# A change to a kernel

A Trainium2 kernel in raw Bass. Each change is traced through the code before it is run; then its result is given, and at the end why.

## The inputs

From the reference program:

~~~python
D_MODEL = 1024
BATCH = 1
SEQ = 128
DEPTH = 2
DEC_BATCH = 1
DEC_SEQ = 512
PAST_LEN = 128
GRID_W = 64
N_EVEN = (DEPTH + 1) // 2
N_ODD = DEPTH // 2
CHUNK = 128
Q_BLOCK = 128
EPS = 1e-6
RET_HEADS = 8
RET_DK = 64
RET_DV = 128
RET_Q = RET_HEADS * RET_DK
RET_V = RET_HEADS * RET_DV
SSM_D_INNER = 1024
SSM_HEADDIM = 64
SSM_HEADS = SSM_D_INNER // SSM_HEADDIM
SSM_GROUPS = 4
SSM_RATIO = SSM_HEADS // SSM_GROUPS
SSM_STATE = 128
SSM_XBC = SSM_D_INNER + 2 * SSM_GROUPS * SSM_STATE
HYB_IN = 2 * RET_Q + 2 * RET_V + SSM_D_INNER + SSM_XBC + SSM_HEADS
HYB_MIX = RET_V + SSM_D_INNER
ATT_HEADS = 16
ATT_KV_HEADS = 4
ATT_RATIO = ATT_HEADS // ATT_KV_HEADS
ATT_HD = 64
ATT_QKV = (ATT_HEADS + 2 * ATT_KV_HEADS) * ATT_HD
ROT_FREQS = ATT_HD // 4
ROPE_BASE = 10000.0
FFN_HIDDEN = 2816
kernel_name = 'hybrid_retention_ssd_gqa_prefix_dit_step'
~~~

The reference program's inputs, by name, type and shape:

~~~text
x_prompt: float32 [1, 128, 1024]
x_sample: float32 [1, 512, 1024]
state_ret: float32 [1, 1, 2, 8, 64, 128]
state_ssm: float32 [1, 1, 2, 16, 128, 64]
cache_attn_k: float32 [1, 1, 128, 4, 64]
cache_attn_v: float32 [1, 1, 128, 4, 64]
c: float32 [1, 1024]
c_ctx: float32 [1024]
w_mod: float32 [2, 1024, 6144]
b_mod: float32 [2, 6144]
norm_mix: float32 [2, 1024]
norm_ffn: float32 [2, 1024]
ffn_w_up: float32 [2, 1024, 5632]
ffn_conv_w: float32 [2, 3, 5632]
ffn_conv_b: float32 [2, 5632]
ffn_w_down: float32 [2, 2816, 1024]
hyb_w_in: float32 [1, 1024, 6160]
hyb_w_out: float32 [1, 2048, 1024]
ret_log_decay: float32 [1, 2, 8]
ret_gn_gain: float32 [1, 1024]
ssm_conv_w: float32 [1, 3, 2048]
ssm_conv_b: float32 [1, 2048]
ssm_a_log: float32 [1, 2, 16]
ssm_dt_bias: float32 [1, 2, 16]
ssm_d: float32 [1, 2, 16]
ssm_norm_gain: float32 [1, 1024]
attn_w_qkv: float32 [1, 1024, 1536]
attn_q_gain: float32 [1, 64]
attn_k_gain: float32 [1, 64]
attn_w_o: float32 [1, 1024, 1024]
~~~

## The kernel

This version passes the check below. Parts that the changes do not touch are left out, as marked.

~~~python
import concourse.bass as bass
from concourse import mybir
from contextlib import ExitStack
D_MODEL, SEQ, DEC, PAST = 1024, 128, 512, 128
KT = D_MODEL // 128
FFN = 2816
FT = FFN // 128
PARTS = [8, 7, 7]
FIRST = [0, 8, 15]
NCH = 5
TOK = 644
HALF = TOK // 2
COL = [0, 130, 258, 386, 514]
PROMPT, SAMPLE = (0, 128), (130, 642)
EMPTY = (128, 642)
RH, RDK, RDV = 8, 64, 128
SH, SG, SR, SN, SP_ = 16, 4, 4, 128, 64
AH, AG, AR, AD = 16, 4, 4, 64
EPS = 1e-6
UNIT = 1024
RAW = 4
C_ID, C_TRIF, C_TRIB, C_NEGF, C_NEGB, C_IJF, C_IJB, C_ONES, C_ID2 = [128 * n for n in range(9)]
C_COMB = C_ID2 + 64
C_SIGN = C_COMB + 2
C_RPOS = C_SIGN + 1
C_EPS = C_RPOS + 4
C_ALL = C_EPS + 1
# ... lines 28 to 58 left out
def build(nc, a, o, upto=None):
    F32, F32R = mybir.dt.float32, mybir.dt.float32r
    ACT, ALU, AX = mybir.ActivationFunctionType, mybir.AluOpType, mybir.AxisListType
    ds = bass.ds
    ADD, SUB, MUL, MAX, MIN = ALU.add, ALU.subtract, ALU.mult, ALU.max, ALU.min
    class Stage:
        pass
    stages, order = {}, []
    def stage(name, K, M, src, fm=True):
        s = Stage()
        s.name, s.K, s.M, s.src, s.fm = name, K, M, src, fm
        s.u0 = sum(t.M for t in order)
        s.f0 = sum(t.M for t in order if t.fm)
# ... lines 72 to 88 stand in the diff
            stage(f"dn{l}{n}", K, 8, a["ffn_down"][l][:, :, first * 128:(first + K) * 128])
    ffn_stages(0)
    stage("qkv", KT, 12, a["qkv"])
    stage("wo", KT, 8, a["attn_o"])
# ... lines 93 to 105 stand in the diff
        def S(name):
            if name not in sems:
                sems[name] = ctx.enter_context(nc.semaphore(name))
            return sems[name]
        def sb(name, shape, dt=F32):
            return ctx.enter_context(nc.sbuf_tensor(name, shape, dt))
        cst = sb("cst", [128, C_ALL])
        ident = cst[:, C_ID:C_ID + 128]
        tri = [cst[:, C_TRIF:C_TRIF + 128], cst[:, C_TRIB:C_TRIB + 128]]
        ones = cst[:, C_ONES:C_ONES + 128]
        eps = cst[:, C_EPS:C_EPS + 1]
        x = sb("x", [128, KT, TOK])
# ... lines 118 to 125 stand in the diff
        gains = sb("gains", [128, 2, 2, KT, 2])
        ssmgain, gngain = sb("ssmgain", [128, KT]), sb("gngain", [128, KT])
        fconv, sconv = sb("fconv", [128, 2, 2 * FT, 4]), sb("sconv", [128, 16, 4])
# ... lines 129 to 135 stand in the diff
        dtp = sb("dtp", [128, 3])
        lrow, lpair = sb("lrow", [128, 16]), sb("lpair", [128, 2, 4])
        drow, dsum = sb("drow", [128, 2, SH]), sb("dsum", [128, SH])
        qkgain = sb("qkgain", [128, 2, 64])
        H_BYTES = 2 * KT * TOK * 4
        h_hi, h_lo = sb("h_hi", [128, KT, TOK], F32R), sb("h_lo", [128, KT, TOK], F32R)
# ... lines 142 to 157 left out
        A = Region(A0, A_BYTES)
        zT = A("zT", [128, KT, TOK])
# ... lines 160 to 178 left out
        A = Region(mark, A0 + A_BYTES - mark)
# ... lines 180 to 193 left out
        A = Region(A0, A_BYTES)
# ... lines 195 to 207 left out
        A = Region(A0, A_BYTES)
        hid_hi, hid_lo = A("hid_hi", [128, 8, TOK], F32R), A("hid_lo", [128, 8, TOK], F32R)
        ps = ctx.enter_context(nc.psum_tensor("ps", [128, 8, 512], F32))
        def pj(f):
            return ps[:, 2 * (f % 2):2 * (f % 2) + 2, 0:HALF]
        flat = ps[:, :, :].rearrange("p b c -> p (b c)")
        TP = flat[:, 2048:2048 + 640].rearrange("p (c t) -> p c t", c=NCH)
        B6, B7 = flat[:, 3072:3584], flat[:, 3584:4096]
        def two(ap):
            return ap.rearrange("p (h c) -> p h c", h=2)
        def tile(t, k):
            return t[:, ds(k, 1), :].rearrange("p a c -> p (a c)")
        def chunk(c):
            return slice(COL[c], COL[c] + 128)
# ... lines 222 to 228 stand in the diff
                n = 0
            if n:
                for r in range(step * peel):
                    body(r, 0)
                with eng.Fori(peel, n) as j:
                    for r in range(step):
                        body(r, j)
            for r in range(step * n, s.M):
# ... lines 237 to 264 stand in the diff
            for k in range(s.K):
                if ready:
                    pe.wait_ge(S(ready[0]), ready[1] + k + 1)
# ... lines 268 to 274 stand in the diff
            eng.wait_ge(S("pe_unit"), s.u0 + r + 1 + step * j)
        def tp_read(s, r):
            return S(f"pj_read{(s.f0 + r) % 2}")
# ... lines 278 to 280 left out
                    eng.wait_ge(S(f"pj_read{q}"), (f + 1 - q) // 2)
        def tp_free(pe, t):
            pe.wait_ge(S("tp_read"), t)
# ... lines 284 to 334 stand in the diff
                act.wait_ge(*ready)
            if n >= 2:
                act.wait_ge(S("sq_add"), n - 1)
            act.activation(sq[:, k % 2, :], src_k, ACT.Square).then_inc(S("sq"), 1)
        def dve_add_square(dve, name, k):
# ... lines 340 to 342 left out
                dve.wait_ge(S("sq_add"), n)
            if k == 0:
# ... lines 345 to 400 stand in the diff
            c = s.c0 + r
            if c >= 2:
                act.wait_ge(S("cv_done"), c - 1 + 4 * j)
            act.activation(two(u_sb[:, r % 2, :]), pj(s.f0 + r), ACT.Copy).then_inc(S("cv_u"), 1)
            act.activation(two(t_sb[:, r % 2, :]), pj(s.f0 + r), ACT.Identity, bias=cw[:, r + 4 * j, 3:4] if isinstance(j, int) else cw[:, ds(r + 4 * j, 1), 3],
                           scale=cw[:, r + 4 * j, 1:2] if isinstance(j, int) else cw[:, ds(r + 4 * j, 1), 1]).then_inc(tp_read(s, r), 1)
        def dve_conv(dve, s, r, j, cw):
# ... lines 408 to 410 left out
            dve.wait_ge(tp_read(s, r), f // 2 + 1 + 2 * j)
            dve.scalar_tensor_tensor(t_sb[:, p, 1:TOK], u_sb[:, p, 0:TOK - 1], w(0), t_sb[:, p, 1:TOK],
                                     MUL, ADD).then_inc(S("cv_mid"), 1)
            dve.wait_ge(S("cv_mid"), c + 1 + 4 * j)
            dve.scalar_tensor_tensor(t_sb[:, p, 0:TOK - 1], u_sb[:, p, 1:TOK], w(2), t_sb[:, p, 0:TOK - 1],
                                     MUL, ADD).then_inc(S("cv_done"), 1)
# ... lines 417 to 432 left out
            dve.tensor_copy(dst, TP).then_inc(S("tp_read"), 1)
        PIECES = [(0, 0, 0, 128, 0), (1, 0, 130, HALF, 130), (1, 1, 0, 320, HALF)]
        def dve_residual(dve, s, r, gate):
            evac_wait(dve, s, r, 0)
            out = pj(s.f0 + r)
            for g, hh, a0, a1, c0 in PIECES:
                xs_ = x[:, r, c0:c0 + a1 - a0]
                ins = dve.scalar_tensor_tensor(xs_, out[:, hh, a0:a1], gate(r, g), xs_, MUL, ADD)
# ... lines 441 to 448 left out
        def dve_out_stage(dve, s, gate, norm=None):
# ... lines 450 to 469 left out
        def act_up(act, s, l):
            cw = fconv[:, l, 2 * FIRST[s.part]:2 * (FIRST[s.part] + PARTS[s.part]), :]
            def body(r, j):
# ... lines 473 to 476 left out
                if r % 2:
                    act.wait_ge(S("cv_done"), s.c0 + r + 4 * j)
                    act.activation(t_sb[:, 0, :], t_sb[:, 0, :], ACT.Silu).then_inc(S("hid_silu"), 1)
                    act.wait_ge(S("hid_mul"), p + 1 + 2 * j)
                    act.activation(tile(hid_hi, r // 2 + 2 * j), hf2[:, 0, :], ACT.Copy).then_inc(S("hid_hi"), 1)
            for_units(act, s, body)
        def dve_up(dve, s, l):
            cw = fconv[:, l, 2 * FIRST[s.part]:2 * (FIRST[s.part] + PARTS[s.part]), :]
            def body(r, j):
                dve_split(dve, s.u0 + r + 2, j)
                dve_conv(dve, s, r, j, cw)
                if r % 2:
                    p = s.p0 + r // 2
                    dve.wait_ge(S("hid_silu"), p + 1 + 2 * j)
                    dve.wait_ge(S("cv_done"), s.c0 + r + 1 + 4 * j)
                    dve.tensor_tensor(hf2[:, 0, :], t_sb[:, 0, :], t_sb[:, 1, :], MUL).then_inc(S("hid_mul"), 1)
                    dve.wait_ge(S("hid_hi"), p + 1 + 2 * j)
                    dve.tensor_tensor(tile(hid_lo, r // 2 + 2 * j), hf2[:, 0, :],
                                      tile(hid_hi, r // 2 + 2 * j).bitcast(F32), SUB).then_inc(S("hid_ready"), 1)
            for_units(dve, s, body)
        for l in range(2):
# ... lines 498 to 515 stand in the diff
            dve.tensor_tensor(dtp[:, 2:3], dtp[:, 1:2], cst[:, C_SIGN:C_SIGN + 1], MUL).then_inc(S("set"), 1)
            dve.tensor_tensor(dsum[:, :], drow[:, 0, :], drow[:, 1, :], ADD).then_inc(S("set"), 1)
        def act_dt(act):
            s = stages["dt"]
            evac_wait(act, s, 0, 0)
            act_split(act, s.u0 + 2)
            act.wait_ge(S("ld_small"), 16 * N_SMALL)
            act.activation(two(da1[:, :]), pj(s.f0), ACT.Identity, bias=dtp[:, 0:1]).then_inc(tp_read(s, 0), 1)
            act.wait_ge(S("da"), 1)
            act.activation(da2[:, :], da2[:, :], ACT.Exp).then_inc(S("da_e"), 1)
            act.wait_ge(S("da_e"), 1)
            act.activation(sT[:, 0, :], da2[:, :], ACT.Ln, bias=1.0).then_inc(S("da_e"), 1)
        def dve_dt(dve):
# ... lines 529 to 531 left out
            def step(ins):
                n[0] += 1
                ins.then_inc(S("da"), 1)
                dve.wait_ge(S("da"), n[0])
            dve.wait_ge(tp_read(s, 0), s.f0 // 2 + 1)
            step(dve.scalar_tensor_tensor(da2[:, :], da1[:, :], -1.0, da1[:, :], MUL, MIN))
            step(dve.tensor_scalar(da1[:, :], da1[:, :], 0.0, None, MAX))
            dve.wait_ge(S("da_e"), 2)
            step(dve.tensor_scalar(sT[:, 1, :], da2[:, :], 1.0, None, ADD))
# ... lines 541 to 547 stand in the diff
            xs_, bc, z = stages["xs"], stages["bc"], stages["z"]
            for r in range(2):
                pe_unit(pe, xs_, r, 0, 2, H)
# ... lines 551 to 563 left out
        def act_ssd_in(act):
            for name in ("xs", "bc"):
                s = stages[name]
                for r in range(8):
                    c = s.c0 + r
                    evac_wait(act, s, r, 0)
# ... lines 570 to 614 left out
        def act_cum(act):
            act.wait_ge(S("cum"), 1)
            all_read(act, stages["z"].f0 + 8)
            act.activation(ecum[:, :, :], B6[:, 0:320].rearrange("p (c h) -> p c h", c=NCH), ACT.Exp).then_inc(S("cum_e"), 1)
            act.activation(etot[:, :, :], B7[:, 0:320].rearrange("p (c h) -> p c h", c=NCH), ACT.Exp).then_inc(S("cum_e"), 1)
# ... lines 620 to 622 left out
            act.activation(cum_r[0:64, :, :], TP[0:64, :, :], ACT.Copy).then_inc(S("cum_e"), 1)
        def dve_cum(dve):
            dve_T(dve, "da", 0, daTM[:, :, :])
            dve.wait_ge(S("cum_e"), 2)
            dve.tensor_copy(wdt[:, :, :], B7[:, 0:320].rearrange("p (c h) -> p c h", c=NCH)).then_inc(S("cum_c"), 1)
            dve.wait_ge(S("cum_c"), 1)
            dve.tensor_tensor(wdt[:, :, :], wdt[:, :, :], B6[:, 0:320].rearrange("p (c h) -> p c h", c=NCH),
                              SUB).then_inc(S("cum_d"), 1)
            dve.wait_ge(S("cum_e"), 4)
            dve.tensor_tensor(wdt[:, :, :], wdt[:, :, :], daTM[:, :, 0:64], MUL).then_inc(S("cum_d"), 1)
            dve.tensor_tensor(cum_r[64:128, :, :], TP[0:64, :, :], cum_r[0:64, :, :].bitcast(F32), SUB).then_inc(S("tp_read"), 1)
        INTO = {(0, 2): 0, (0, 3): 1, (0, 4): 2, (1, 3): 3, (1, 2): 4, (1, 1): 5}
        KV = [(0, 0), (1, 0), (0, 1), (0, 2), (0, 3), (1, 4), (1, 3), (1, 2)]
        def pe_ssd(pe):
            t0 = tp_base["ssd"]
            all_read(pe, stages["z"].f0 + 8)
# ... lines 639 to 645 stand in the diff
                flat_ = flat[:, 1024 * d:1024 * d + 640].rearrange("p (c t) -> p c t", c=NCH)
                sel = id2_r[:, ds(4 * g + row, 1)].to_broadcast([128, 128])
                nsel = nid2_r[:, ds(4 * g + row, 1)].to_broadcast([128, 128])
# ... lines 649 to 655 left out
            def group(g):
# ... lines 657 to 660 left out
                last.then_inc(S("tp_full"), 1)
                for d in range(2):
                    D(g, 0, d)
                for r in range(SR):
# ... lines 665 to 670 left out
                    for n, (d, c) in enumerate(KV):
                        last = pe.matmul(B6[:, n * 64:(n + 1) * 64], bTM[:, c, ds(g * 128, 128)], xv[:, r % 2, 2 + d, c, :],
                                         start=True, stop=True)
# ... lines 674 to 679 stand in the diff
                                             start=(d == 0), stop=(d == 1))
                    last.then_inc(S("ssd_y"), 1)
# ... lines 682 to 689 left out
                    if r % 2:
# ... lines 691 to 695 left out
                        last.then_inc(S("tp_full"), 1)
            for g in range(SG):
                group(g)
        def act_ssd(act):
            t0, f0 = tp_base["ssd"], tpf_base["ssd"]
# ... lines 701 to 711 left out
        def dve_ssd(dve):
            t0, f0 = tp_base["ssd"], tpf_base["ssd"]
            dve.wait_ge(S("ld_s0"), 16)
            dve.wait_ge(S("cum_d"), 2)
            with dve.Fori(0, SG) as g:
                for r in range(SR):
# ... lines 718 to 731 left out
                    for k in range(3):
                        for d in range(2):
# ... lines 734 to 738 left out
                            ins = dve.scalar_tensor_tensor(
# ... lines 740 to 749 left out
                    for d in range(2):
                        ins = dve.tensor_tensor(inter[:, d, :, :], B6[:, d * 256:(d + 1) * 256].rearrange("p (c v) -> p c v", c=4),
# ... lines 752 to 764 left out
                        dve.tensor_tensor(zs, zs, TP[:, 1:5, :], MUL).then_inc(S("tp_read"), 1)
        def pe_ret_in(pe):
            qk, v, g_ = stages["qk"], stages["v"], stages["g"]
# ... lines 768 to 791 left out
        def act_ret_in(act):
            for name in ("qk", "v", "g"):
                s = stages[name]
                for r in range(8):
                    evac_wait(act, s, r, 0)
                    act_split(act, s.u0 + r + 2)
                    src = pj(s.f0 + r)
                    if name == "qk":
                        ins = act.activation(two(qkT[:, r, :]), src, ACT.Copy, scale=RDK ** -0.5 if r >= 4 else 1.0)
                    elif name == "v":
                        if r >= 2:
                            act.wait_ge(S("tp_full"), tpf_base["v"] + r - 1)
                        ins = act.activation(two(sT2[:, r % 2, :]), src, ACT.Copy)
                    else:
                        ins = act.activation(two(gT[:, r, :]), src, ACT.Silu)
# ... lines 807 to 869 left out
        def act_ret(act):
# ... lines 871 to 873 left out
            with act.Fori(0, 4) as p:
                for d in range(2):
                    for e in range(2):
                        act.activation(kw[:, d, :, 64 * e:64 * e + 64], kTM[:, :, ds(p * 128 + 64 * e, 64)], ACT.Copy,
                                       scale=rdec[:, 2 + d, ds(2 * p + e + 8 * d, 1)]).then_inc(S("ret_kw"), 1)
# ... lines 879 to 951 left out
                    dve.tensor_tensor(h_lo[:, k - 1, :], gT[:, k - 1, :], h_hi[:, k - 1, :].bitcast(F32), SUB).then_inc(S("h_ready"), 1)
# ... lines 953 to 984 left out
                dve.tensor_copy(dst, TP).then_inc(S("tp_read"), 1)
# ... lines 986 to 1001 left out
        def dve_qk(dve):
            n = [0]
            def step(ins):
# ... lines 1005 to 1012 left out
            for c in range(NCH):
                xc = qkv[:, c, 0:QK].rearrange("p (h d) -> p h d", d=AD)
                step(dve.tensor_tensor(xc, xc, astat[:, 2, c, :].unsqueeze(2).to_broadcast([128, AH + AG, AD]), MUL))
                for g, (h0, h1) in enumerate(((0, AH), (AH, AH + AG))):
                    ins = dve.tensor_tensor(xc[:, h0:h1, :], xc[:, h0:h1, :],
# ... lines 1018 to 1028 left out
                for b in range(2):
                    ins = dve.tensor_tensor(r5[:, :, :, b, :], x5[:, :, :, 1 - b, :],
# ... lines 1031 to 1042 left out
                    dve.tensor_copy(kT[:, m - 8, 2:6, :], TP[:, 1:5, :]).then_inc(S("tp_read"), 1)
        ROPED = 1 + 2 * NCH + 2 * (NCH - 1)
        def pe_qkT(pe):
            pe.wait_ge(S("at_v"), ROPED)
            for m in range(12):
                tp_free(pe, tp_base["qkT"] + m)
                for c in range(NCH):
# ... lines 1050 to 1052 left out
                    at = AH * AD + (m - 8) * AD
# ... lines 1054 to 1066 left out
        def pe_att(pe):
            t0 = tp_base["att"]
# ... lines 1069 to 1071 left out
            for g in range(AG):
# ... lines 1073 to 1090 left out
                def values(k, part):
# ... lines 1092 to 1097 left out
                    for b in range(b0 + p0, min(b0 + p1, b1)):
                        at = (AH + AG) * AD + g * AD
# ... lines 1100 to 1113 left out
        def act_att(act):
            t0, f0 = tp_base["att"], tpf_base["att"]
            with act.Fori(0, AG) as g:
                def probs(n):
# ... lines 1118 to 1120 left out
                    act.activation(Pr[:, n % 2, 0:width(c)], flat[:, 1024 * (n % 2):1024 * (n % 2) + width(c)], ACT.Exp,
                                   bias=amax[:, n % 2, 0:1], accum_out=asum[:, n % 2, 0:1]).then_inc(S("at_e"), 1)
# ... lines 1123 to 1142 left out
        def dve_att(dve):
            dve.wait_ge(S("at_v"), ROPED)
            for h in H:
                for at in EMPTY:
                    ins = dve.memset(h[:, :, at:at + 2].bitcast(F32), 0.0)
# ... lines 1148 to 1174 left out
        def gate(l, part):
            return lambda k, g: modcol(l, part, k, g)
        def gain(l, w):
            return lambda k, g: gains[:, l, w, k, g:g + 1]
# ... lines 1179 to 1181 left out
        def _(sp):
            sp.dma_start(cond[:, :, :], a["cond"]).then_inc(S("ld_cond"), 16)
            sp.dma_start(cst[:, :], a["consts"]).then_inc(S("ld_cst"), 16)
            for t, src in ((bmod, a["b_mod"]), (norms, a["norms"]), (ssmgain, a["ssm_gain"]), (gngain, a["gn_gain"]),
                           (fconv, a["ffn_conv"]), (sconv, a["ssm_conv"]), (dtp[:, 0:2], a["dt_params"]),
                           (lpair, a["decay_pair"])):
                sp.dma_start(t if t.__class__.__name__ == "AP" else t[tuple([slice(None)] * len(t.shape))], src).then_inc(S("ld_small"), 16)
            sp.dma_start(lrow[:, :], a["decay"].partition_broadcast(128)).then_inc(S("ld_small"), 16)
            sp.dma_start(drow[:, :, :], a["ssm_d"].partition_broadcast(128)).then_inc(S("ld_small"), 16)
            sp.dma_start(qkgain[:, :, :], a["qk_gain"].partition_broadcast(128)).then_inc(S("ld_small"), 16)
            sp.dma_start(x[:, :, :], a["x"]).then_inc(S("ld_small"), 16)
            for s in order:
                if s.name == "qkv":
                    sp.wait_ge(S("h_ready"), KT * (APPLIED.index("retT") + 1))
# ... lines 1196 to 1205 stand in the diff
                else:
                    rest = 0
                for r in range(rest, s.M):
                    sp_unit(sp, s, r, 0)
            all_read(sp, order[-1].f0 + 8)
            sp.dma_start(o["y"], x[:, :, :]).then_inc(S("st_y"), 16)
            sp.wait_ge(S("st_y"), 16)
        @block.scalar
        def _(act):
# ... lines 1215 to 1229 stand in the diff
            act.dma_start(s0[:, :, :, :], a["s_ssm"]).then_inc(S("ld_s0"), 16)
            act_cum(act)
            act_ssd(act)
# ... lines 1233 to 1239 stand in the diff
            act_root(act, "normS")
            act_apply(act, "normS")
            act_out_stage(act, stages["wo_ssm"])
            act_ret_setup(act)
            act.dma_start(s0r[:, :, :, :], a["s_ret"]).then_inc(S("ld_s0r"), 16)
            act_ret(act)
            act.wait_ge(S("ret_so"), 4)
            act.dma_start(o["s_ret"], soutr[:, :, :, :]).then_inc(S("st_ret"), 16)
# ... lines 1248 to 1261 stand in the diff
            act_qk(act)
            act.wait_ge(S("at_v"), 3)
            act.dma_start(o["k"], qkv[:, 0, AH * AD:QK]).then_inc(S("st_kv"), 16)
            act.dma_start(o["v"], qkv[:, 0, QK:QK + AG * AD]).then_inc(S("st_kv"), 16)
# ... lines 1266 to 1272 stand in the diff
                act_out_stage(act, stages[f"dn1{n}"])
# ... lines 1274 to 1338 stand in the diff
                pe_stage(pe, s, H, hready("norm01") if n == 0 else None)
                pe_stage(pe, stages[f"dn0{n}"], HID, ("hid_ready", s.p0))
            pe_norm(pe, "norm10")
# ... lines 1342 to 1351 left out
                pe_stage(pe, stages[f"dn1{n}"], HID, ("hid_ready", s.p0))
    return nc
def _tiles(w, cols=128):
# ... lines 1355 to 1363 stand in the diff
    return np.ascontiguousarray(np.moveaxis(v, -1, 0))
def kernel(x_prompt, x_sample, state_ret, state_ssm, cache_attn_k, cache_attn_v, c, c_ctx,
           w_mod, b_mod, norm_mix, norm_ffn, ffn_w_up, ffn_conv_w, ffn_conv_b, ffn_w_down,
# ... lines 1367 to 1372 left out
    A = {}
    xf = np.zeros((128, KT, TOK), f32)
    xf[:, :, PROMPT[0]:PROMPT[1]] = _feat(x_prompt[0]).transpose(0, 2, 1)
    xf[:, :, SAMPLE[0]:SAMPLE[1]] = _feat(x_sample[0]).transpose(0, 2, 1)
    A["x"] = xf
# ... lines 1378 to 1384 stand in the diff
    dt = np.zeros((D_MODEL, 128), f32)
    for at in range(0, 128, 32):
        dt[:, at:at + SH] = w[:, 6144:6160]
# ... lines 1388 to 1399 left out
    for at in range(0, 128, 64):
# ... lines 1401 to 1419 left out
    ins, arrays = {}, {}
    for name, v in A.items():
        v = np.ascontiguousarray(v, dtype=f32)
        arrays[f"in_{name}"] = v
        ins[name] = nc.dram_tensor(f"in_{name}", v.shape, f, kind="ExternalInput").ap()
# ... lines 1425 to 1434 left out
~~~

## The check

Each version is built for the chip and then run in the instruction-level simulator with its race detector on. The run must end, and the outputs must be finite and agree with the reference within bounds. A version can fail by a data race, a semaphore race, a deadlock, NaN or inf, wrong values, a read of memory that it has not written, or a refusal by the build. The simulator fills memory that was never written with NaN and refuses most reads of bytes that still belong to an earlier tile.

## Change 1, to the kernel above

~~~diff
--- before.py
+++ after.py
@@ -72,17 +72,17 @@
         stages[name] = s
         order.append(s)
     hyb = a["hyb_in"]
-    stage("mod0", KT, 48, a["w_mod"][0], fm=False)
+    stage("modA", KT, 2 * KT, a["w_mod"][0:2 * KT], fm=False)
     stage("dt", KT, 1, hyb[0:1])
     stage("xs", KT, 8, hyb[1:9])
     stage("bc", KT, 8, hyb[9:17])
     stage("z", KT, 8, hyb[17:25])
+    stage("modB", KT, 96 - 2 * KT, a["w_mod"][2 * KT:96], fm=False)
     stage("qk", KT, 8, hyb[25:33])
     stage("v", KT, 8, hyb[33:41])
     stage("g", KT, 8, hyb[41:49])
     stage("wo_ssm", KT, 8, a["hyb_out"][1])
     stage("wo_ret", KT, 8, a["hyb_out"][0])
-    stage("mod1", KT, 48, a["w_mod"][1], fm=False)
     def ffn_stages(l):
         for n, (first, K) in enumerate(zip(FIRST, PARTS)):
             stage(f"up{l}{n}", KT, 2 * K, a["ffn_up"][l, 2 * first:2 * (first + K)])
@@ -93,13 +93,15 @@
     ffn_stages(1)
     KOF = [s.K for s in order for _ in range(s.M)]
     UNITS = len(KOF)
+    WHOLE = [not s.fm for s in order for _ in range(s.M)]
+    SI = [sum(not m for m in WHOLE[:b]) for b in range(UNITS)]
     tp_base, tpf_base, n, full = {}, {}, 0, 0
-    for name, uses in (("mod0", 12), ("norm00", 1), ("xs", 8), ("b", 4), ("da", 1), ("cumT", 1), ("ssd", 12),
-                       ("k", 4), ("v", 8), ("normS", 1), ("retT", 8), ("mod1", 12), ("norm01", 1),
+    for name, uses in (("norm00", 1), ("xs", 8), ("b", 4), ("da", 1), ("cumT", 1), ("ssd", 12), ("again", 1),
+                       ("k", 4), ("v", 8), ("normS", 1), ("retT", 8), ("norm01", 1),
                        ("norm10", 1), ("qkv", 12), ("qkT", 12), ("att", AG * NCH * AR), ("norm11", 1)):
         tp_base[name], tpf_base[name] = n, full
         n += uses
-        full += 0 if name in ("mod0", "mod1") else uses
+        full += uses
     ctx = ExitStack()
     with ctx:
         sems = {}
@@ -118,8 +120,6 @@
         raw = sb("raw", [128, RAW, UNIT])
         w_hi, w_lo = sb("w_hi", [128, 2, UNIT], F32R), sb("w_lo", [128, 2, UNIT], F32R)
         cond, csil = sb("cond", [128, KT, 2]), sb("csil", [128, KT, 2])
-        cond_r = sb("cond_r", [128, KT, 128], F32R)
-        modrow = sb("modrow", [4, 512])
         modT = sb("modT", [128, 2, 48, 2])
         bmod = sb("bmod", [128, 2, 48])
         norms = sb("norms", [128, 2, 2, KT])
@@ -129,7 +129,7 @@
         ident_r = sb("ident_r", [128, 128], F32R)
         id2_r, nid2_r = sb("id2_r", [128, 64], F32R), sb("nid2_r", [128, 64], F32R)
         neg_r = sb("neg_r", [128, 2, 128], F32R)
-        ssq, rstd = sb("ssq", [128, TOK]), sb("rstd", [128, TOK])
+        ssq, rs = sb("ssq", [128, TOK]), sb("rs", [128, 2, NCH])
         hf2 = sb("hf2", [128, 2, TOK])
         u_sb, t_sb = sb("u_sb", [128, 2, TOK]), sb("t_sb", [128, 2, TOK])
         sq, tn = u_sb, t_sb
@@ -222,7 +222,8 @@
         def for_units(eng, s, body, step=4, peel=0, look=2):
             n = 0
             while step * (n + 1) <= s.M and all(
-                s.u0 + step * n + r + look < UNITS and KOF[s.u0 + step * n + r + look] == s.K for r in range(step)
+                s.u0 + step * n + r + look < UNITS and KOF[s.u0 + step * n + r + look] == s.K
+                and not WHOLE[s.u0 + step * n + r + look] for r in range(step)
             ):
                 n += 1
             if n < peel + 2:
@@ -237,28 +238,35 @@
                 body(r, 0)
         def sp_unit(sp, s, r, j):
             b = s.u0 + r
-            if b >= RAW or not isinstance(j, int):
-                sp.wait_ge(S("w_lo"), b - RAW + 1 + 4 * j)
+            if not isinstance(j, int):
+                if s.fm:
+                    sp.wait_ge(S("w_lo"), SI[b] - 3 + 4 * j)
+                else:
+                    sp.wait_ge(S("pe_unit"), b - 3 + 4 * j)
+            elif b >= RAW and WHOLE[b - RAW]:
+                sp.wait_ge(S("pe_unit"), b - RAW + 1)
+            elif b >= RAW:
+                sp.wait_ge(S("w_lo"), SI[b - RAW] + 1)
             sp.dma_start(raw[:, b % RAW, 0:s.K * 128],
                          s.src[ds(r + 4 * j, 1)].rearrange("a p n -> (a p) n")).then_inc(S(f"w_in{b % RAW}"), 16)
         def act_split(act, b, j=0):
-            if b >= UNITS:
+            if b >= UNITS or WHOLE[b]:
                 return
-            n = KOF[b] * 128
-            if b >= 2:
+            n, i = KOF[b] * 128, SI[b]
+            if i >= 2:
                 act.wait_ge(S("pe_unit"), b - 1 + 4 * j)
             act.wait_ge(S(f"w_in{b % RAW}"), 16 * (b // RAW + 1) + 16 * j)
-            act.activation(w_hi[:, b % 2, 0:n], raw[:, b % RAW, 0:n], ACT.Copy).then_inc(S("w_hi"), 1)
+            act.activation(w_hi[:, i % 2, 0:n], raw[:, b % RAW, 0:n], ACT.Copy).then_inc(S("w_hi"), 1)
         def dve_split(dve, b, j=0):
-            if b >= UNITS:
+            if b >= UNITS or WHOLE[b]:
                 return
-            n = KOF[b] * 128
-            dve.wait_ge(S("w_hi"), b + 1 + 4 * j)
-            dve.tensor_tensor(w_lo[:, b % 2, 0:n], raw[:, b % RAW, 0:n], w_hi[:, b % 2, 0:n].bitcast(F32),
+            n, i = KOF[b] * 128, SI[b]
+            dve.wait_ge(S("w_hi"), i + 1 + 4 * j)
+            dve.tensor_tensor(w_lo[:, i % 2, 0:n], raw[:, b % RAW, 0:n], w_hi[:, i % 2, 0:n].bitcast(F32),
                               SUB).then_inc(S("w_lo"), 1)
         def pe_unit(pe, s, r, j, step, X, ready=None):
-            b, f = s.u0 + r, s.f0 + r
-            pe.wait_ge(S("w_lo"), b + 1 + step * j)
+            i, f = SI[s.u0 + r], s.f0 + r
+            pe.wait_ge(S("w_lo"), i + 1 + step * j)
             if f >= 2 or not isinstance(j, int):
                 pe.wait_ge(S(f"pj_read{f % 2}"), f // 2 + (step // 2) * j)
             out = pj(f)
@@ -268,7 +276,7 @@
                 ws = slice(k * 128, (k + 1) * 128)
                 for n, (w, v) in enumerate(((w_hi, X[0]), (w_hi, X[1]), (w_lo, X[0]))):
                     for hh in range(2):
-                        last = pe.matmul(out[:, hh, :], w[:, b % 2, ws], v[:, k, hh * HALF:(hh + 1) * HALF],
+                        last = pe.matmul(out[:, hh, :], w[:, i % 2, ws], v[:, k, hh * HALF:(hh + 1) * HALF],
                                          start=(k == 0 and n == 0), stop=(k == s.K - 1 and n == 2))
             last.then_inc(S("pe_unit"), 1)
         def evac_wait(eng, s, r, j, step=4):
@@ -284,51 +292,39 @@
         def tp_full(eng, t):
             eng.wait_ge(S("tp_full"), t + 1)
         H, HID = (h_hi, h_lo), (hid_hi, hid_lo)
-        def pe_mod(pe, l):
-            s, t0 = stages[f"mod{l}"], tp_base[f"mod{l}"]
-            if t0:
-                tp_free(pe, t0)
-            with pe.Fori(0, 12) as q:
+        def pe_mod_unit(pe, s, r, j, out):
+            b = s.u0 + r
+            pe.wait_ge(S(f"w_in{b % RAW}"), 16 * (b // RAW + 1) + 16 * j)
+            for k in range(KT):
+                last = pe.matmul(out, raw[:, b % RAW, k * 128:(k + 1) * 128], csil[:, k, :],
+                                 start=(k == 0), stop=(k == KT - 1))
+            last.then_inc(S("pe_unit"), 1)
+        def pe_modA(pe):
+            s = stages["modA"]
+            with pe.Fori(0, s.M // 4) as j:
                 for r in range(4):
-                    b = s.u0 + r
-                    pe.wait_ge(S("w_lo"), b + 1 + 4 * q)
-                    for k in range(2):
-                        for n, w in enumerate((w_hi, w_lo)):
-                            last = pe.matmul(flat[:, 2048:2560], cond_r[:, 2 * r + k, :],
-                                             w[:, b % 2, k * 512:(k + 1) * 512],
-                                             start=(r + k + n == 0), stop=(r == 3 and k == 1 and n == 1))
-                    last.then_inc(S("pe_unit"), 1)
-                pe.wait_ge(S("tp_read"), t0 + q + 1)
-                for c in range(4):
-                    last = pe.matmul(B6[:, ds(8 * q + 2 * c, 2)], modrow[0:4, c * 128:(c + 1) * 128],
-                                     cst[0:4, C_COMB:C_COMB + 2], start=True, stop=True)
-                last.then_inc(S("mod_cols"), 1)
-        def act_mod(act, l):
-            s, t0 = stages[f"mod{l}"], tp_base[f"mod{l}"]
-            with act.Fori(0, 12) as q:
-                for r in range(4):
-                    evac_wait(act, s, r, q)
-                    act_split(act, s.u0 + r + 2, q)
-                act.activation(modrow[:, :], flat[0:4, 2048:2560], ACT.Copy).then_inc(S("tp_read"), 1)
-                act.wait_ge(S("mod_cols"), 12 * l + q + 1)
-        def dve_mod(dve, l):
-            s = stages[f"mod{l}"]
-            with dve.Fori(0, 12) as q:
-                for r in range(4):
-                    dve_split(dve, s.u0 + r + 2, q)
-            dve.wait_ge(S("mod_cols"), 12 * (l + 1))
-            dve.tensor_tensor(modT[:, l, :, :], B6[:, 0:96].rearrange("p (m g) -> p m g", g=2),
-                              bmod[:, l, :].unsqueeze(2).to_broadcast([128, 48, 2]), ADD).then_inc(S("mod_done"), 1)
-            dve.wait_ge(S("mod_done"), 3 * l + 1)
-            for w in range(2):
+                    pe_mod_unit(pe, s, r, j, B6[:, ds(2 * r + 8 * j, 2)])
+        MODB = 320
+        ALL_MODS = modT[:, :, :, :].rearrange("p l m g -> p (l m) g")
+        ALL_BIAS = bmod[:, :, :].rearrange("p l m -> p (l m)")
+        def dve_mod(dve, name, src):
+            s = stages[name]
+            t0, t1 = (0, s.M) if name == "modA" else (stages["modA"].M, 96)
+            dve.wait_ge(S("pe_unit"), s.u0 + s.M)
+            dve.tensor_tensor(ALL_MODS[:, t0:t1, :], src.rearrange("p (m g) -> p m g", g=2),
+                              ALL_BIAS[:, t0:t1].unsqueeze(2).to_broadcast([128, t1 - t0, 2]), ADD).then_inc(S("mod"), 1)
+            dve.wait_ge(S("mod"), 1 if name == "modA" else 3)
+            for l, w in ((0, 0),) if name == "modA" else ((0, 1), (1, 0), (1, 1)):
                 part = modT[:, l, (3 * w + 1) * KT:(3 * w + 2) * KT, :]
-                dve.scalar_tensor_tensor(gains[:, l, w, :, :], part, 1.0,
-                                         norms[:, l, w, :].unsqueeze(2).to_broadcast([128, KT, 2]),
-                                         ADD, MUL).then_inc(S("mod_done"), 1)
+                ins = dve.scalar_tensor_tensor(gains[:, l, w, :, :], part, 1.0,
+                                               norms[:, l, w, :].unsqueeze(2).to_broadcast([128, KT, 2]), ADD, MUL)
+            ins.then_inc(S("mod"), 1)
+            dve.wait_ge(S("mod"), 2 if name == "modA" else 4)
         def modcol(l, part, k, g):
             return modT[:, l, part * KT + k, g:g + 1]
         NORMS = ["norm00", "normS", "norm01", "norm10", "norm11"]
         APPLIED = ["norm00", "again", "normS", "retT", "norm01", "norm10", "norm11"]
+        BY_RSTD = [p for p in APPLIED if p != "retT"]
         def act_square(act, name, k, src_k, ready=None):
             n = KT * NORMS.index(name) + k
             if ready:
@@ -345,56 +341,62 @@
                 dve.tensor_copy(ssq[:, :], sq[:, 0, :]).then_inc(S("sq_add"), 1)
             else:
                 dve.tensor_tensor(ssq[:, :], ssq[:, :], sq[:, k % 2, :], ADD).then_inc(S("sq_add"), 1)
+        MS = flat[:, 2048 + 640:2048 + 640 + NCH]
         def pe_norm(pe, name):
             pe.wait_ge(S("sq_add"), KT * (NORMS.index(name) + 1))
             tp_free(pe, tp_base[name])
-            for hh in range(2):
-                last = pe.matmul(ps[:, 4 + hh, 0:HALF], ones, ssq[:, hh * HALF:(hh + 1) * HALF], start=True, stop=True)
+            for c in range(NCH):
+                last = pe.matmul(MS[:, c:c + 1], ssq[:, chunk(c)], ones[:, 0:1], start=True, stop=True)
+            last.then_inc(S("ms"), 1)
+            pe_spread(pe, name)
+        def pe_spread(pe, name):
+            pe.wait_ge(S("rstd"), 1 if name == "again" else NORMS.index(name) + 1)
+            tp_free(pe, tp_base[name])
+            for c in range(NCH):
+                last = pe.matmul(TP[:, c, :], rs[:, 1, c:c + 1].to_broadcast([128, 128]), ident, start=True, stop=True)
             last.then_inc(S("tp_full"), 1)
         def act_root(act, name):
-            tp_full(act, tpf_base[name])
-            if NORMS.index(name):
-                act.wait_ge(S("h_ready"), KT * APPLIED.index(name))
-            act.activation(two(rstd[:, :]), ps[:, 4:6, 0:HALF], ACT.Sqrt, bias=eps,
-                           scale=1.0 / D_MODEL).then_inc(S("tp_read"), 1)
+            act.wait_ge(S("ms"), NORMS.index(name) + 1)
+            act.activation(rs[:, 0, :], MS, ACT.Sqrt, bias=eps, scale=1.0 / D_MODEL).then_inc(S("root"), 1)
         def dve_rstd(dve, name):
-            dve.wait_ge(S("tp_read"), tp_base[name] + 1)
-            dve.reciprocal(rstd[:, :], rstd[:, :]).then_inc(S("rstd"), 1)
-        def dve_apply(dve, name, src, scale, shift, nr):
-            n0 = KT * APPLIED.index(name)
-            m0 = KT * [p for p in APPLIED if p != "retT"].index(name)
-            if shift is not None:
-                if n0:
-                    dve.wait_ge(S("h_hi"), n0)
+            dve.wait_ge(S("root"), NORMS.index(name) + 1)
+            dve.reciprocal(rs[:, 1, :], rs[:, 0, :]).then_inc(S("rstd"), 1)
+        GROUPS = ((PROMPT, 0), (SAMPLE, 128))
+        def dve_apply(dve, name, src, scale, shift):
+            n0, m0 = KT * APPLIED.index(name), KT * BY_RSTD.index(name)
+            for h in H:
                 for at in EMPTY:
-                    ins = dve.memset(hf2[:, :, at:at + 2], 0.0)
-                ins.then_inc(S("hf_empty"), 1)
-            dve.wait_ge(S("rstd"), nr)
+                    dve.memset(h[:, :, at:at + 2].bitcast(F32), 0.0)
+            tp_full(dve, tpf_base[name])
             for k in range(KT + 1):
-                n, m = n0 + k, m0 + k
                 if k < KT:
-                    if m >= 1:
-                        dve.wait_ge(S("hf"), m)
-                    dve.tensor_tensor(tn[:, 0, :], src[:, k, :], rstd[:, :], MUL).then_inc(S("tn"), 1)
-                    if n >= 2:
-                        dve.wait_ge(S("h_ready"), n - 1)
-                    dve.wait_ge(S("tn"), m + 1)
+                    if k == 0 and n0:
+                        dve.wait_ge(S("h_hi"), n0)
+                    for g, ((c0, c1), at) in enumerate(GROUPS):
+                        ins = dve.scalar_tensor_tensor(tn[:, k % 2, c0:c1], src[:, k, c0:c1], scale(k, g),
+                                                       flat[:, 2048 + at:2048 + at + c1 - c0], MUL, MUL)
+                    ins.then_inc(S("tn"), 1)
+                if k:
+                    dve.wait_ge(S("h_hi"), n0 + k)
+                    for g, ((c0, c1), at) in enumerate(GROUPS):
+                        hi = h_hi[:, k - 1, c0:c1].bitcast(F32)
+                        if shift is None:
+                            ins = dve.tensor_tensor(h_lo[:, k - 1, c0:c1], tn[:, (k - 1) % 2, c0:c1], hi, SUB)
+                        else:
+                            ins = dve.scalar_tensor_tensor(h_lo[:, k - 1, c0:c1], tn[:, (k - 1) % 2, c0:c1],
+                                                           shift(k - 1, g), hi, ADD, SUB)
+                    ins.then_inc(S("h_ready"), 1)
+            dve.memset(ssq[:, 0:1], 0.0).then_inc(S("tp_read"), 1)
+        def act_apply(act, name, shift=None):
+            m0 = KT * BY_RSTD.index(name)
+            for k in range(KT):
+                act.wait_ge(S("tn"), m0 + k + 1)
+                for g, ((c0, c1), at) in enumerate(GROUPS):
                     if shift is None:
-                        dve.tensor_scalar(hf2[:, k % 2, :], tn[:, 0, :], scale(k, 0), None, MUL).then_inc(S("hf"), 1)
+                        ins = act.activation(h_hi[:, k, c0:c1], tn[:, k % 2, c0:c1], ACT.Copy)
                     else:
-                        for g, (c0, c1) in enumerate((PROMPT, SAMPLE)):
-                            ins = dve.tensor_scalar(hf2[:, k % 2, c0:c1], tn[:, 0, c0:c1], scale(k, g), shift(k, g),
-                                                    MUL, ADD)
-                        ins.then_inc(S("hf"), 1)
-                if k:
-                    dve.wait_ge(S("h_hi"), n)
-                    dve.tensor_tensor(h_lo[:, k - 1, :], hf2[:, (k - 1) % 2, :], h_hi[:, k - 1, :].bitcast(F32),
-                                      SUB).then_inc(S("h_ready"), 1)
-        def act_apply(act, name):
-            m0 = KT * [p for p in APPLIED if p != "retT"].index(name)
-            for k in range(KT):
-                act.wait_ge(S("hf"), m0 + k + 1)
-                act.activation(h_hi[:, k, :], hf2[:, k % 2, :], ACT.Copy).then_inc(S("h_hi"), 1)
+                        ins = act.activation(h_hi[:, k, c0:c1], tn[:, k % 2, c0:c1], ACT.Identity, bias=shift(k, g))
+                ins.then_inc(S("h_hi"), 1)
         def hready(name):
             return ("h_ready", KT * APPLIED.index(name))
         def act_conv_in(act, s, r, j, cw):
@@ -498,18 +500,11 @@
             for n in range(3):
                 stages[f"up{l}{n}"].part = n
         def dve_setup(dve):
-            dve.memset(cond_r[:, :, :].bitcast(F32), 0.0).then_inc(S("set"), 1)
-            dve.memset(hf2[:, :, :], 0.0).then_inc(S("set"), 1)
             dve.wait_ge(S("ld_cst"), 16)
             dve.tensor_copy(ident_r[:, :], ident).then_inc(S("set"), 1)
             dve.tensor_copy(id2_r[:, :], cst[:, C_ID2:C_ID2 + 64]).then_inc(S("set"), 1)
             dve.tensor_scalar(nid2_r[:, :], cst[:, C_ID2:C_ID2 + 64], -1.0, None, MUL).then_inc(S("set"), 1)
             dve.tensor_copy(neg_r[:, :, :], cst[:, C_NEGF:C_NEGF + 256].rearrange("p (d c) -> p d c", d=2)).then_inc(S("set"), 1)
-            dve.wait_ge(S("csil"), 1)
-            dve.wait_ge(S("set"), 1)
-            dve.tensor_copy(cond_r[:, :, 0:2], csil[:, :, :]).then_inc(S("set"), 1)
-            dve.wait_ge(S("set"), 7)
-            dve.tensor_tensor(cond_r[:, :, 2:4], csil[:, :, :], cond_r[:, :, 0:2].bitcast(F32), SUB).then_inc(S("set"), 1)
         def dve_small(dve):
             dve.wait_ge(S("ld_small"), 16 * N_SMALL)
             dve.wait_ge(S("dtp"), 1)
@@ -541,7 +536,7 @@
             step(dve.scalar_tensor_tensor(sT[:, 1, :], sT[:, 1, :], -1.0, da2[:, :], ADD, SUB))
             step(dve.tensor_tensor(da1[:, :], da1[:, :], sT[:, 0, :], ADD))
             step(dve.tensor_tensor(da1[:, :], da1[:, :], sT[:, 1, :], SUB))
-            dve.wait_ge(S("set"), 9)
+            dve.wait_ge(S("set"), 6)
             step(dve.tensor_scalar(daT[:, :], da1[:, :], dtp[:, 2:3], None, MUL))
             assert n[0] == 7
         def pe_ssd_in(pe):
@@ -639,7 +634,7 @@
             pe.wait_ge(S("tp_read"), t0)
             pe.wait_ge(S("cum_e"), 4)
             pe.wait_ge(S("cum_d"), 2)
-            pe.wait_ge(S("set"), 6)
+            pe.wait_ge(S("set"), 4)
             def D(g, r, d):
                 pe.wait_ge(S("ssd_E"), 8 * g + (2 * r + d - 1 if r else 0))
                 out, row = ps[:, 2 * d:2 * d + 2, :], 32 * d + r
@@ -674,6 +669,8 @@
                     last.then_inc(S("ssd_kv"), 1)
                     pe.wait_ge(S("ssd_pt"), 2 * h + 2)
                     pe.wait_ge(S("ssd_yr"), h)
+                    for m in range(5 * h, 5 * h + 5):
+                        pe_mod_unit(pe, stages["modB"], m, 0, B7[:, MODB + 2 * m:MODB + 2 * m + 2])
                     for c in range(NCH):
                         for d in range(2):
                             last = pe.matmul(B7[:, c * 64:(c + 1) * 64], E[:, d, c, :], xv[:, r % 2, d, c, :],
@@ -1196,10 +1193,9 @@
                     sp.dma_start(kT[:, :, 1, :], a["k_past"]).then_inc(S("ld_past"), 16)
                     sp.dma_start(vpast[:, :], a["v_past"]).then_inc(S("ld_past"), 16)
                 if s.M // 4 >= 2:
-                    first = 0 if s.u0 else 1
-                    for r in range(4 * first):
+                    for r in range(4):
                         sp_unit(sp, s, r, 0)
-                    with sp.Fori(first, s.M // 4) as j:
+                    with sp.Fori(1, s.M // 4) as j:
                         for r in range(4):
                             sp_unit(sp, s, r, j)
                     rest = s.M // 4 * 4
@@ -1215,15 +1211,14 @@
             act.wait_ge(S("ld_cond"), 16)
             act.activation(csil[:, :, :], cond[:, :, :], ACT.Silu).then_inc(S("csil"), 1)
             act.wait_ge(S("ld_cst"), 16)
-            act_split(act, 0)
-            act_split(act, 1)
-            act_mod(act, 0)
+            for r in range(2):
+                act_split(act, stages["dt"].u0 + r)
             act.wait_ge(S("ld_small"), 16 * N_SMALL)
             act.activation(dtp[:, 1:2], dtp[:, 1:2], ACT.Exp).then_inc(S("dtp"), 1)
             for k in range(KT):
                 act_square(act, "norm00", k, x[:, k, :])
             act_root(act, "norm00")
-            act_apply(act, "norm00")
+            act_apply(act, "norm00", gate(0, 0))
             act_dt(act)
             act_ssd_in(act)
             act.wait_ge(S("pe_unit"), stages["z"].u0 + 8)
@@ -1233,7 +1228,9 @@
             act.wait_ge(S("ssd_so"), SH)
             act.dma_start(o["s_ssm"], sout[:, :, :, :]).then_inc(S("st_ssm"), 16)
             act.wait_ge(S("st_ssm"), 16)
-            act_apply(act, "again")
+            for r in range(2):
+                act_split(act, stages["qk"].u0 + r)
+            act_apply(act, "again", gate(0, 0))
             act_ret_in(act)
             for k in range(KT):
                 act_square(act, "normS", k, zT[:, k, :])
@@ -1248,14 +1245,13 @@
             act.wait_ge(S("st_ret"), 16)
             act_ret_out(act)
             act_out_stage(act, stages["wo_ret"], "norm01")
-            act_mod(act, 1)
             act_root(act, "norm01")
-            act_apply(act, "norm01")
+            act_apply(act, "norm01", gate(0, 3))
             for n in range(3):
                 act_up(act, stages[f"up0{n}"], 0)
                 act_out_stage(act, stages[f"dn0{n}"], "norm10" if n == 2 else None)
             act_root(act, "norm10")
-            act_apply(act, "norm10")
+            act_apply(act, "norm10", gate(1, 0))
             act_qkv(act)
             act.wait_ge(S("pe_unit"), stages["qkv"].u0 + 12)
             act.dma_start(rope[:, :, :, :], a["rope"]).then_inc(S("ld_rope"), 16)
@@ -1266,7 +1262,7 @@
             act_att(act)
             act_out_stage(act, stages["wo"], "norm11")
             act_root(act, "norm11")
-            act_apply(act, "norm11")
+            act_apply(act, "norm11", gate(1, 3))
             act.wait_ge(S("st_kv"), 32)
             for n in range(3):
                 act_up(act, stages[f"up1{n}"], 1)
@@ -1274,65 +1270,66 @@
         @block.vector
         def _(dve):
             dve_setup(dve)
-            dve_split(dve, 0)
-            dve_split(dve, 1)
-            dve_mod(dve, 0)
             dve_small(dve)
+            for r in range(2):
+                dve_split(dve, stages["dt"].u0 + r)
+            dve_mod(dve, "modA", B6[:, 0:4 * KT])
             for k in range(KT):
                 dve_add_square(dve, "norm00", k)
             dve_rstd(dve, "norm00")
-            dve.wait_ge(S("mod_done"), 3)
-            dve_apply(dve, "norm00", x, gain(0, 0), gate(0, 0), 1)
+            dve_apply(dve, "norm00", x, gain(0, 0), gate(0, 0))
             dve_dt(dve)
             dve_ssd_in(dve)
             dve_cum(dve)
             dve_ssd(dve)
             dve.wait_ge(S("st_ssm"), 16)
-            dve_apply(dve, "again", x, gain(0, 0), gate(0, 0), 1)
+            dve_mod(dve, "modB", B7[:, MODB:MODB + 160])
+            for r in range(2):
+                dve_split(dve, stages["qk"].u0 + r)
+            dve_apply(dve, "again", x, gain(0, 0), gate(0, 0))
             dve_ret_in(dve)
             for k in range(KT):
                 dve_add_square(dve, "normS", k)
             dve_rstd(dve, "normS")
             dve.wait_ge(S("pe_unit"), stages["g"].u0 + 8)
-            dve_apply(dve, "normS", zT, lambda k, g: ssmgain[:, k:k + 1], None, 2)
+            dve_apply(dve, "normS", zT, lambda k, g: ssmgain[:, k:k + 1], None)
             dve_out_stage(dve, stages["wo_ssm"], gate(0, 2))
             dve_ret_setup(dve)
             dve_ret(dve)
             dve_ret_out(dve)
             dve_out_stage(dve, stages["wo_ret"], gate(0, 2), "norm01")
-            dve_mod(dve, 1)
             dve_rstd(dve, "norm01")
-            dve_apply(dve, "norm01", x, gain(0, 1), gate(0, 3), 3)
+            dve_apply(dve, "norm01", x, gain(0, 1), gate(0, 3))
             for n in range(3):
                 dve_up(dve, stages[f"up0{n}"], 0)
                 dve_out_stage(dve, stages[f"dn0{n}"], gate(0, 5), "norm10" if n == 2 else None)
             dve_rstd(dve, "norm10")
-            dve_apply(dve, "norm10", x, gain(1, 0), gate(1, 0), 4)
+            dve_apply(dve, "norm10", x, gain(1, 0), gate(1, 0))
             dve_qkv(dve)
             dve_qk(dve)
             dve_att(dve)
             dve_out_stage(dve, stages["wo"], gate(1, 2), "norm11")
             dve_rstd(dve, "norm11")
-            dve_apply(dve, "norm11", x, gain(1, 1), gate(1, 3), 5)
+            dve_apply(dve, "norm11", x, gain(1, 1), gate(1, 3))
             for n in range(3):
                 dve_up(dve, stages[f"up1{n}"], 1)
                 dve_out_stage(dve, stages[f"dn1{n}"], gate(1, 5))
         @block.tensor
         def _(pe):
-            pe.wait_ge(S("set"), 8)
-            pe_mod(pe, 0)
+            pe.wait_ge(S("csil"), 1)
+            pe_modA(pe)
             pe_norm(pe, "norm00")
             pe_unit(pe, stages["dt"], 0, 0, 2, H, hready("norm00"))
             pe_ssd_in(pe)
             pe_cum(pe)
             pe_ssd(pe)
+            pe_spread(pe, "again")
             pe_ret_in(pe)
             pe_norm(pe, "normS")
             pe_stage(pe, stages["wo_ssm"], H, hready("normS"))
             pe_ret(pe)
             pe_ret_out(pe)
             pe_stage(pe, stages["wo_ret"], H, hready("retT"))
-            pe_mod(pe, 1)
             pe_norm(pe, "norm01")
             for n in range(3):
                 s = stages[f"up0{n}"]
@@ -1355,9 +1352,6 @@
     import numpy as np
     k, m = w.shape
     return np.ascontiguousarray(w.reshape(k // 128, 128, m // cols, cols).transpose(2, 1, 0, 3)).reshape(m // cols, 128, -1)
-def _mod_units(w):
-    import numpy as np
-    return np.ascontiguousarray(w.reshape(4, 2, 128, 12, 512).transpose(3, 0, 2, 1, 4)).reshape(48, 128, 1024)
 def _feat(v):
     import numpy as np
     v = v.reshape(v.shape[:-1] + (v.shape[-1] // 128, 128))
@@ -1378,7 +1372,7 @@
     A["cond"] = np.ascontiguousarray(_feat(np.stack([c_ctx, c[0]])).transpose(0, 2, 1))
     A["consts"] = constants()
     A["rope"] = rope_tables()
-    A["w_mod"] = np.stack([_mod_units(w) for w in w_mod])
+    A["w_mod"] = np.concatenate([_tiles(w) for w in w_mod])
     A["b_mod"] = _feat(b_mod)
     A["norms"] = _feat(np.stack([norm_mix, norm_ffn], 1))
     w = hyb_w_in[0]
~~~

### Trace

1. Hunks in order.
- Stages: `mod0`/`mod1` become `modA` (16 units) and `modB` (80 units, after `z`).
- `WHOLE` and `SI` are new; `tp_base` drops the mod entries and gains `("again", 1)`.
- `cond_r` and `modrow` go; `rstd` becomes `rs` [128, 2, 5].
- `for_units` stops its loop before a WHOLE look-ahead.
- `sp_unit`, `act_split`, `dve_split`, `pe_unit`: `w_lo`/`w_hi` counts and slots follow `SI`.
- `pe_mod_unit`, `pe_modA`, `dve_mod`: matmuls from `raw` and `csil` into B6 and B7, semaphore `mod`.
- `MS`, `pe_norm`, `pe_spread`, `act_root`, `dve_rstd`: semaphores `ms`, `root`, `rstd`.
- `dve_apply`/`act_apply`: two `tn` slots, rstd read from PSUM, memsets of `h_hi`/`h_lo` EMPTY columns.
- `dve_setup` shrinks; `set` waits become 6 and 4.
- `pe_ssd` gains five modB units per head.
- The SP loop always peels four units; engine bodies and the host layout follow.

2. Unit numbers: modA 0–15, dt 16, xs 17–24, bc 25–32, z 33–40, modB 41–120, qk 121–128. SI[16]=0, SI[40]=24, SI[41..121]=25, SI[122]=26.

3. SP slot reuse. modA peeled units b=0–3 wait for nothing. In the loop, r=0, j=1 loads unit 4 after `pe_unit >= 0-3+4 = 1`, which is unit 0 consumed. Unit 16 waits `pe_unit >= 13` (unit 12). For xs, peeled 17–19 wait for `pe_unit` 14–16, and unit 20 waits `w_lo >= SI[16]+1 = 1`. In the loop, unit 21 waits `w_lo >= 1-3+4 = 2`, the split of unit 17. modB peeled 41–44 wait `w_lo` 22–25; unit 45 waits `pe_unit >= 42`. qk peeled 121–124 wait `pe_unit` 118–121; unit 125 waits `w_lo >= 26`. Every slot's previous reader is covered.

4. `w_hi` slots. Does `pe_unit >= b-1` still free slot i%2? For qk0, i=25, slot 1 was last used by unit 39, and the wait is 120. For qk1, slot 0 was last used by unit 40, and the wait is 121. ACT issues both after `act_ssd`, and PE runs all modB units inside `pe_ssd`, so no cycle forms. The first splits (b=16, 17; i=0, 1) need DMAs that wait only on PE's modA units, which need `csil` and `w_in`. These are met.

5. `set` counts: four increments in `dve_setup` and two in `dve_small` give 6, matching the new waits of 6 and 4. The removed `pe.wait_ge(S("set"), 8)` also carried `ld_cst` and `ident_r` to PE. PE's first `ones` use follows `sq_add`, which DVE raises after its `ld_cst` wait. `ident_r` is read later, after DVE's `wait set >= 6` in `dve_dt`, through left-out lines.

6. `mod` semaphore: modA adds 1, waits 1, adds 1, waits 2. modB reaches 3, then 4. Only DVE increments it, and each wait precedes the next increment, so the values are unambiguous. Shapes: `B6[:, 0:32]` gives 16×2, and `B7[:, 320:480]` gives 80×2. `bmod` and `norms` are covered by the `ld_small` wait in `dve_small`, now placed first. ACT reads `shift` after `tn`, which follows `mod >= 2`.

7. PSUM for modB. Columns 320–479 share bank 7 with `B7[:, c*64:(c+1)*64]`, columns 0–319. The Trainium skill (PSUM — Partial Sum Buffer) states that a first matmul clears the written-bits of the bank but not the data. Each modB group of eight matmuls finishes before the next `start`, so its sums stay intact. The writes follow `ssd_yr >= h`, the same wait that guards the y matmuls in that bank. `dve_mod` reads after `pe_unit >= 121` and after `dve_ssd`. Whether `pe_ret_in` writes B6/B7 before that read lies in left-out lines; its units wait on `hready("again")`, which DVE raises later.

8. `MS` is flat 2688–2692, in bank 5 beside TP's columns 2560–2687. PE writes it after `tp_free`; ACT reads after `ms`. `pe_spread` waits `rstd`, which follows `root`, so ACT has left bank 5. `tp_read` gets one increment per apply, including `again`, which matches the table entry, and `tp_full` gets one per spread. TP chunk c sits at 128·c, so the prompt reads at 0 and the sample at 128–639. `rs[:, 1]` survives until `again`, since `normS` comes later.

9. The closing `dve.memset(ssq[:, 0:1], 0.0).then_inc(S("tp_read"), 1)`. PE's read of `ssq` was ordered by `ms`, `root` and DVE's wait. The next `tensor_copy(ssq[:, :], ...)` is a same-engine write over that column, and its waits are partly left out. This is a possible write-after-write that stays open.

10. The opening memsets, `dve.memset(h[:, :, at:at + 2].bitcast(F32), 0.0)`, carry no increment and no wait before them. For `again`, the earlier readers include the PE matmuls of z over all 644 columns; DVE has passed `dve_ssd`, which waits on later PE work. For `normS`, `pe_unit >= g.u0+8` stands before. PE reads these columns after `h_ready`, raised by a later DVE instruction with no wait on the memsets. That order rests on the DVE queue and on the waits for `tn`, `h_hi` and `h_ready`. The version of `dve_att` shown attaches `ins` to its memsets, evidently for a semaphore; here none exists.

11. `tn` slot reuse on DVE. At k=2 DVE writes `tn[:, 0]`. ACT's read of slot 0 (k=0) is covered, because trip k=1 waited `h_hi >= n0+1`. DVE's own read of slot 0 is the `h_lo[:, 0]` instruction of trip k=1, issued directly before, with no wait on `h_ready`. The removed line `dve.wait_ge(S("h_ready"), n - 1)` guarded exactly this kind of reuse of `hf2`, and `dve.wait_ge(S("hf"), m)` guarded `tn`. Both waits are gone. The Trainium skill (VectorE: DVE Perf Modes) states that an instruction which is not held may start before earlier ones finish, and that the drain is no visibility fence. Is the k=2 write held? By the page's model, all operands start in quadrant 0 as before, so it is not. The write of `tn[:, 0, 0:128]` and `[130:642]` is therefore unordered against the read of the same bytes. This occurs on every schedule, first in `norm00` at k=2 and again at every k up to 7.

12. DVE's read of `tn` at trip k is ordered after its own write through `tn` → ACT → `h_hi`. `tn` aliases `t_sb`; the EMPTY columns are not read here. `hf2` lost its setup memset, but `dve_up` writes `hf2[:, 0, :]` whole before reading. One PSUM input per DVE instruction holds. The fp32 matmuls with 1 or 2 moving columns and a broadcast stationary operand are new; the Trainium skill does not say they are refused.

13. Weighing. Counts, slots and banks close, and no deadlock appears. The build risk of step 12 is small. The certain fault is the unguarded same-engine reuse of `tn` in step 11, met early in `norm00`. The unsignalled memsets of step 10 and the `ssq` write of step 9 rank behind it. The forecast is that the race detector reports a data race in `dve_apply`.

Verdict before the run: it fails with a data race (chance of passing: 30 in 100).

### Result

The version failed with a data race.

~~~text
RaceCondition: Single-core race (core 0)
WRITE(raw) without proper synchronization with prior op READ(raw) which is DVE instruction #8, but this WRITE is only synchronized with DVE instructions through #7. The current op is SDMA packets on HWDGE queue of SP (qSPDynamicHW) engines 0,1,2,3,4,5,6,7,8,9,10,11,12,13,14,15 (#35 on engine 0).
Prior Instruction I-3439 : DVE TensorTensor wait:S[w_hi]>=2 out=[dt.float32r@w_lo_set+1024:[[2048, 128], [1, 1024]]] in=[dt.float32@raw_set+1024:[[4096, 128], [1, 1024]], dt.float32@w_hi_set+1024:[[2048, 128], [1, 1024]]] op=AluOpType.subtract  update:S[w_lo]++1
Current Instruction I-184 :  SP DMACopy wait:S[pe_unit]>=14 out=[dt.float32@raw_set+1024:[[4096, 128], [1, 1024]]] in=[dt.float32@in_hyb_in_set+655360:[[1024, 128], [1, 1024]]] queue=qSPDynamicHW mode=Copy oob_is_err=True cce_op=AluOpType.bypass single_packet=False ant_dge_precooked=True  update:S[w_in1]+=16
~~~

## Trying a fix

The message has an SP copy into `raw` slot 1 racing DVE's `w_lo` split of that slot, unit 17. The source offset 655360 is 5 × 131072, so the copy loads `hyb[5]`, unit 21, yet waits `pe_unit` 14. Step 3 expected `w_lo` 2. The change's `sp.Fori(1, s.M // 4)` makes one trip for an eight-unit stage, and the message shows `j` arriving there as the plain integer 1. `sp_unit` then takes its integer branch, which ignores `j`: b = 17 tests `WHOLE[13]` and waits 13 + 1. The removed wait counted `4 * j`. The repair must find the slot's previous unit from b + 4j in both integer branches; this also mends every other eight-unit stage, while `for_units` already refuses single trips.

~~~diff
--- before.py
+++ after.py
@@ -244,8 +244,8 @@
                 else:
                     sp.wait_ge(S("pe_unit"), b - 3 + 4 * j)
-            elif b >= RAW and WHOLE[b - RAW]:
-                sp.wait_ge(S("pe_unit"), b - RAW + 1)
-            elif b >= RAW:
-                sp.wait_ge(S("w_lo"), SI[b - RAW] + 1)
+            elif b + 4 * j >= RAW and WHOLE[b + 4 * j - RAW]:
+                sp.wait_ge(S("pe_unit"), b + 4 * j - RAW + 1)
+            elif b + 4 * j >= RAW:
+                sp.wait_ge(S("w_lo"), SI[b + 4 * j - RAW] + 1)
             sp.dma_start(raw[:, b % RAW, 0:s.K * 128],
                          s.src[ds(r + 4 * j, 1)].rearrange("a p n -> (a p) n")).then_inc(S(f"w_in{b % RAW}"), 16)
~~~

Unit 21 now waits `w_lo` >= SI[17] + 1 = 2, the split named in the message. Peeled units have j = 0 and keep their waits, and register trips are untouched, so no count moves and no cycle appears. The first fault may have hidden others: the reuse of `tn` without a wait in step 11, or accesses resting on left-out lines. A later read and write on one in-order engine may well be accepted, so passing is likelier than not. Chance of passing: 70 in 100.

The patched version failed with a data race.

~~~text
RaceCondition: Single-core race (core 0)
WRITE(t_sb) without proper synchronization with prior op READ(t_sb) which is DVE instruction #28, but this WRITE is only synchronized with DVE instructions through #25.
Prior Instruction I-3480 : DVE TensorScalarPtr wait:S[h_hi]>=1 out=[dt.float32r@h_lo_set:[[5152, 128], [1, 128]]] in=[dt.float32@t_sb_set:[[1288, 128], [1, 128]], dt.float32@modT_set:[[192, 128], [1, 1]], dt.float32@h_hi_set:[[5152, 128], [1, 128]]] op0=AluOpType.add reverse0=False op1=AluOpType.subtract reverse1=False apply_transpose=False is_tensor_scalar_addr=False is_scalar_tensor_tensor=True is_tensor_tensor_scan=False negate_second_output=False 
[cut]
~~~

### A second try, on top of the first

The first fault is gone: the `raw` race no longer shows, and one that it hid does, that of step 11. The prior instruction I-3480 reads `t_sb`, which is `tn`, in columns 0–127 of slot 0 for `h_lo`, after `h_hi` 1. The current instruction is cut; it is likely the k = 2 write of `tn[:, 0]`. Numbers fit: the k = 0 pair ends at DVE #25, k = 1 takes #26 and #27, and the `h_lo` pair starts at #28. `h_hi` 1 follows `tn` 1, so it vouches only through #25. The change dropped the `h_ready` wait, `n - 1`. Trip k reuses the slot read by `h_lo` k − 2, whose increment brings `h_ready` to n0 + k − 1; restoring that wait in `dve_apply` covers every norm.

~~~diff
--- before.py
+++ after.py
@@ -373,4 +373,6 @@
                     if k == 0 and n0:
                         dve.wait_ge(S("h_hi"), n0)
+                    if k >= 2:
+                        dve.wait_ge(S("h_ready"), n0 + k - 1)
                     for g, ((c0, c1), at) in enumerate(GROUPS):
                         ins = dve.scalar_tensor_tensor(tn[:, k % 2, c0:c1], src[:, k, c0:c1], scale(k, g),
~~~

At k = 2 the wait asks `h_ready` n0 + 1, raised by the second `h_lo` instruction of trip 1, so both reads of slot 0 are covered. DVE raised that count one trip earlier, so no deadlock arises. The first `tn` writes of each apply follow `tp_full`, which in the norms depends on a later `rstd`. The memsets of steps 9 and 10 appear covered by later self-waits. What remains is left-out lines and numerical bounds. Chance of passing: 77 in 100.

The patched version passed the check.

The runs bear out both hunks in order: the first removed the `raw` report, and the second, tested only with it, led to a pass in the simulator (not run on a chip). The patch cures both reuses; no run shows whether a chip would meet the second. The first forecast's "may well be accepted" was wrong: the detector refused that reuse. The check reports no other place.

## Why change 1 failed

A `raw` slot may be refilled only after its previous reader signals; before the change, `sp_unit` added `4 * j` for any kind of `j`. A chip could be harmed too: the Trainium skill (Trainium Architecture — The Big Picture) says engines synchronize only through semaphores, so weights could be overwritten (not run). The detector also wants a wait that covers a DVE read, or an explicit drain, before DVE overwrites its bytes; the `hf` wait did that for `tn`.

The trace in hindsight. The outcome was right, but step 11 named the second fault, not the reported one: the `tn` reuse is real to the detector and showed once the `raw` race was mended.

Step 3 is false: "unit 21 waits `w_lo >= 1-3+4 = 2`"; it waits `pe_unit >= 14`. "Unit 125 waits `w_lo >= 26`" is likely `pe_unit >= 118` (not run). "Every slot's previous reader is covered" fails for slot 1, and by the same constant branches for units 22 to 24 in the other slots (not in the message). It guessed that `Fori` yields a symbolic `j`. Step 13's "Counts, slots and banks close" repeats that error.

The memsets of steps 9 and 10 remain in the patched version, which settles them for the simulator only; the build accepted the matmuls of step 12. Step 12 is false where it calls fp32 matmuls with two moving columns new: the removed `pe_mod` had them, with `cst[0:4, C_COMB:C_COMB + 2]` as the moving operand. Steps 5, 7 and 9 rested on left-out lines.

To carry over. When a helper branches on `isinstance(j, int)` and a change alters the helper or the bounds of the `Fori` that calls it, count the trips for each stage size. Check that the integer branch still gives the right wait for a nonzero `j`. When a change gives a buffer a new reader, its reuse must be ordered after that reader. A first report may hide another race, such as one that the trace found.
